# A change to a kernel

A Trainium2 kernel in Tile for eight cores. Each change is traced through the code before it is run; then its result is given, and at the end why.

## The inputs

From the reference program:

~~~python
D_MODEL = 4096
BATCH = 1
SEQ = 256
DEPTH = 1
CHUNK = 64
LEFT_CHUNKS = 8
BAND = LEFT_CHUNKS + 1
ATT_WIDTH = D_MODEL // 2
CONV_WIDTH = D_MODEL - ATT_WIDTH
N_HEADS = 16
HEAD_DIM = ATT_WIDTH // N_HEADS
MAX_REL = 256
CONV_K = 31
PLE_DIM = 256
EPS = 1e-6
NEG_INF = -1e30
IN_COLS = 4 * ATT_WIDTH + 3 * CONV_WIDTH
kernel_name = "hymba_chunked_attn_conformer_conv_block"
_drawn_inputs = setup_float32
def setup_float32(seed: int = 0) -> dict:
    key = jax.random.key(0)
    ks = jax.random.split(key, 20)
    n = jax.random.normal
    f = jnp.float32
    return {
        "x": n(ks[0], (BATCH, SEQ, D_MODEL), f),
        "p": n(ks[1], (DEPTH, BATCH, SEQ, PLE_DIM), f),
        "norm_in_g": 1.0 + 0.05 * n(ks[2], (DEPTH, D_MODEL), f),
        "w_in": n(ks[3], (DEPTH, D_MODEL, IN_COLS), f) * D_MODEL ** -0.5,
        "rel_table": 0.1 * n(ks[4], (DEPTH, N_HEADS, 2 * MAX_REL + 1), f),
        "w_dw": n(ks[5], (DEPTH, CONV_K, CONV_WIDTH), f) * CONV_K ** -0.5,
        "b_dw": 0.02 * n(ks[6], (DEPTH, CONV_WIDTH), f),
        "conv_ln_g": 1.0 + 0.05 * n(ks[7], (DEPTH, CONV_WIDTH), f),
        "conv_ln_b": 0.02 * n(ks[8], (DEPTH, CONV_WIDTH), f),
        "w_pw": n(ks[9], (DEPTH, CONV_WIDTH, CONV_WIDTH), f) * CONV_WIDTH ** -0.5,
        "b_pw": 0.02 * n(ks[10], (DEPTH, CONV_WIDTH), f),
        "attn_out_g": 1.0 + 0.05 * n(ks[11], (DEPTH, ATT_WIDTH), f),
        "conv_out_g": 1.0 + 0.05 * n(ks[12], (DEPTH, CONV_WIDTH), f),
        "w_out": n(ks[13], (DEPTH, D_MODEL, D_MODEL), f) * D_MODEL ** -0.5,
        "ple_norm_g": 1.0 + 0.05 * n(ks[14], (DEPTH, D_MODEL), f),
        "w_ple_gate": n(ks[15], (DEPTH, D_MODEL, D_MODEL), f) * D_MODEL ** -0.5,
        "b_ple_gate": 0.02 * n(ks[16], (DEPTH, D_MODEL), f),
        "w_ple": n(ks[17], (DEPTH, PLE_DIM, D_MODEL), f) * PLE_DIM ** -0.5,
        "final_g": 1.0 + 0.05 * n(ks[18], (D_MODEL,), f),
    }
def setup_float32(seed=0):
    import zlib
    import numpy as np
    out = dict(_drawn_inputs(seed))
    spreads = {}
    factors = {'b_dw': 3.814,
     'conv_ln_g': 2.827,
     'conv_ln_b': 8.0,
     'b_pw': 5.087,
     'attn_out_g': 3.434,
     'conv_out_g': 3.451,
     'ple_norm_g': 27.21,
     'b_ple_gate': 64.0}
    for name, (base, spread) in spreads.items():
        noise = np.random.default_rng([zlib.crc32(name.encode()), seed]).standard_normal(out[name].shape)
        drawn = base * np.exp(spread * noise) if base else spread * noise
        out[name] = __import__('jax').numpy.asarray(drawn.astype(out[name].dtype))
    for name, factor in factors.items():
        out[name] = (out[name] * factor).astype(out[name].dtype)
    return out
def setup_inputs():
    return {k: jnp.asarray(v).astype(jnp.bfloat16) for k, v in setup_float32(0).items()}
~~~

## The kernel

This version passes the check below.

~~~python
import concourse.bass as bass
import concourse.tile as tile
from concourse import mybir
from concourse.kernels.custom_comms.operand import DstId, remote_transfer
from concourse.libnrt import PhysicalAddress, get_dma_mask_from_physical, logical_to_physical_core_id
from concourse.masks import make_identity
BF = mybir.dt.bfloat16
F32 = mybir.dt.float32
AF = mybir.ActivationFunctionType
ALU = mybir.AluOpType
AX = mybir.AxisListType
ENG = mybir.EngineType
CORES = ("core_a", "core_b", "hbm")
EPS = 1e-6
NEG = -1e30
def input_shard_spec():
    return {
        "rel_table": (None, CORES, None),
        "w_dw": (None, None, CORES),
        "b_dw": (None, CORES),
        "conv_ln_g": (None, CORES),
        "conv_ln_b": (None, CORES),
        "w_pw": (None, None, CORES),
        "b_pw": (None, CORES),
        "attn_out_g": (None, CORES),
        "conv_out_g": (None, CORES),
        "w_out": (None, None, CORES),
        "ple_norm_g": (None, CORES),
        "w_ple_gate": (None, None, CORES),
        "b_ple_gate": (None, CORES),
        "w_ple": (None, None, CORES),
        "final_g": (CORES,),
    }
def kernel(tc: tile.TileContext, ins: dict, outs: list) -> None:
    nc = tc.nc
    out = outs[0]
    with (
        tc.sbuf_pool(name="const", bufs=1) as cp,
        tc.sbuf_pool(name="wgt", bufs=1) as wp,
        tc.sbuf_pool(name="work", bufs=1) as sb,
        tc.psum_pool(name="ps", bufs=1) as pp,
    ):
        _body(tc, nc, ins, out, cp, wp, sb, pp)
def _body(tc, nc, ins, out, cp, wp, sb, pp):
    x = ins["x"][0]
    w_in = ins["w_in"][0]
    pid = nc.sync.partition_id()
    def ct(shape, dt, name):
        return cp.tile(shape, dt, name=name, tag=name)
    def wt(shape, dt, name, tag=None, bufs=1):
        return sb.tile(shape, dt, name=name, tag=tag or name, bufs=bufs)
    def acc(name):
        return pp.tile([128, 512], F32, name=name, tag="acc", bufs=5)
    def trp(shape, dt, name):
        return pp.tile(shape, dt, name=name, tag="tr", bufs=3)
    def wchunk(shape, name):
        return wp.tile(shape, BF, name=name, tag="w", bufs=19)
    st_all = ct([128, 8, 4], F32, "st_all")
    s_full = ct([128, 8, 514], BF, "s_all")
    s_all = s_full[:, :, 0:512]
    ya_all = ct([128, 8, 516], BF, "ya_all")
    yc_all = ct([128, 8, 516], BF, "yc_all")
    h1_all = ct([128, 8, 514], BF, "h1_all")
    h_all = [s_full, h1_all]
    o_all = [ya_all[:], yc_all[:]]
    with (
        tc.manual_schedule(engines={ENG.PE, ENG.SP, ENG.DVE, ENG.Activation, ENG.Pool}),
        tc.collective(
            replica_groups=[list(range(8))],
            shared_outs=[t[:] for t in (st_all, s_full, ya_all, yc_all, h1_all)],
            sems=9,
        ) as cc,
    ):
        def exchange(i, dst, src):
            inc = cc.remote_dma_broadcast_einops(
                dst[:].bitcast(mybir.dt.uint16) if dst.dtype == BF else dst[:], src[:].bitcast(mybir.dt.uint16) if src.dtype == BF else src[:], remote_sem=cc.sems[i], repeat="R p f -> S p R f"
            )
            cc.wait_inc(cc.sems[i], inc, acquire=[dst[:]])
        vec0 = ct([32, 128], BF, "vec0")
        nc.scalar.dma_start(out=vec0[:], in_=ins["norm_in_g"][0].rearrange("(a b) -> a b", b=128))
        warm = ct([128, 512], BF, "warm")
        nc.vector.memset(warm[:], 0.0)
        wps = acc("warm_ps")
        for _ in range(6):
            nc.tensor.matmul(wps[:], lhsT=warm[:, 0:128], rhs=warm[:], start=True, stop=True)
        ident = ct([128, 128], BF, "ident")
        make_identity(nc, ident[:])
        xs, wa = [], []
        def load_g1(ci):
            xc = wt([128, 2, 512], BF, f"xs{ci}", "xs", 4)
            nc.sync.dma_start(out=xc[:], in_=x[:, ci * 512:(ci + 1) * 512].rearrange("(t p) k -> p t k", p=128))
            xs.append(xc)
            wc = wchunk([128, 4, 512], f"wa{ci}")
            for g in range(2):
                src = w_in[ci * 512:(ci + 1) * 512, bass.ds(pid * 256 + (8192 + 2048 * g), 256)]
                nc.sync.dma_start(out=wc[:, :, g * 256:(g + 1) * 256], in_=src.rearrange("(c p) n -> p c n", p=128))
            wa.append(wc)
        for ci in range(8):
            load_g1(ci)
        identf = ct([128, 128], F32, "identf")
        make_identity(nc, identf[:])
        antid = ct([128, 128], BF, "antid")
        nc.gpsimd.memset(antid[:], 0.0)
        nc.gpsimd.affine_select(out=antid[:], in_=antid[:], compare_op=ALU.not_equal, fill=1.0,
                                base=-127, pattern=[[1, 128]], channel_multiplier=1)
        onesf = ct([128, 128], F32, "onesf")
        nc.vector.memset(onesf[:], 1.0)
        onesb = ct([128, 1], BF, "onesb")
        nc.vector.memset(onesb[:], 1.0)
        mhalf = ct([128, 2], F32, "mhalf")
        nc.vector.memset(mhalf[:], -0.5)
        vec1 = ct([78, 128], BF, "vec1")
        nc.gpsimd.dma_start(out=vec1[0:62, :], in_=ins["w_dw"][0].rearrange("k (j p) -> (k j) p", p=128))
        row = 62
        vrow = {}
        for nm in ("b_dw", "conv_ln_g", "conv_ln_b", "b_pw", "attn_out_g", "conv_out_g", "ple_norm_g"):
            n = ins[nm].shape[1] // 128
            nc.gpsimd.dma_start(out=vec1[row:row + n, :], in_=ins[nm][0].rearrange("(a b) -> a b", b=128))
            vrow[nm] = row
            row += n
        hank = [ct([128, 256], BF, f"hank{h}") for h in range(2)]
        for h in range(2):
            base = ins["rel_table"][0, h:h + 1, 129:385]
            ap = bass.AP(base.tensor, base.offset, [[1, 128], [1, 256]])
            nc.gpsimd.dma_start(out=hank[h][:], in_=ap)
            nc.gpsimd.memset(hank[h][0:64, 0:64], NEG)
        p_sb = ct([128, 2, 256], BF, "p_sb")
        nc.gpsimd.dma_start(out=p_sb[:], in_=ins["p"][0, 0].rearrange("(t p) k -> p t k", p=128))
        b_bc = ct([128, 512], BF, "b_bc")
        nc.gpsimd.dma_start(out=b_bc[:], in_=ins["b_ple_gate"][0:1, :].broadcast_to([128, 512]))
        gf_bc = ct([128, 512], BF, "gf_bc")
        nc.gpsimd.dma_start(out=gf_bc[:], in_=ins["final_g"][:].unsqueeze(0).broadcast_to([128, 512]))
        def gate_dma(dma, behind):
            if behind is not None:
                tc.add_manual_dep(dma.ins, behind.ins.name, mybir.DependencyInfo(mybir.DependencyClass.Sync, mybir.DependencyReason.DATA),
                                  reason="the exchange goes first")
        def load_in(name, base, behind=None):
            tiles = []
            for c in range(4):
                t = wchunk([128, 8, 256], f"{name}{c}")
                src = w_in[c * 1024:(c + 1) * 1024, bass.ds(pid * 256 + base, 256)]
                gate_dma(nc.sync.dma_start(out=t[:], in_=src.rearrange("(c p) n -> p c n", p=128)), behind if c == 0 else None)
                tiles.append(t)
            return lambda kt: tiles[kt // 8][:, kt % 8, :]
        def load_512(name, w, cs, behind=None):
            for c in cs:
                t = wchunk([128, 4, 512], f"{name}{c}")
                gate_dma(nc.sync.dma_start(out=t[:], in_=w[c * 512:(c + 1) * 512, :].rearrange("(c p) n -> p c n", p=128)), behind if c == cs[0] else None)
                big[name].append(t)
        big = {"wo": [], "wg": []}
        wo = lambda kt: big["wo"][kt // 4][:, kt % 4, :]
        wg = lambda kt: big["wg"][kt // 4][:, kt % 4, :]
        wq = load_in("wq", 0)
        wk = load_in("wk", 2048)
        wv = load_in("wv", 4096)
        wza = load_in("wza", 6144)
        gin_ps = trp([128, 32], BF, "gin_ps")
        nc.tensor.transpose(gin_ps[:], vec0[:], ident[0:32, 0:32])
        gin = ct([128, 32], F32, "gin")
        nc.vector.tensor_copy(gin[:], gin_ps[:])
        xT = [ct([128, 256], BF, f"xT{k}") for k in range(32)]
        ssq = ct([128, 2, 8], F32, "ssq")
        def xpose(kt):
            ci, q = kt // 4, kt % 4
            tp = trp([128, 256], BF, f"xtp{kt}")
            for t in range(2):
                nc.tensor.transpose(tp[:, t * 128:(t + 1) * 128], xs[ci][:, t, q * 128:(q + 1) * 128], ident[:])
            nc.vector.tensor_scalar(out=xT[kt][:], in0=tp[:], scalar1=gin[:, kt:kt + 1], scalar2=None, op0=ALU.mult)
            if q == 0:
                for t in range(2):
                    jk = wt([128, 512], BF, f"sqj{kt}_{t}", "sqj", 2)
                    nc.scalar.activation(jk[:], xs[ci][:, t, :], AF.Square, accum_out=ssq[:, t, ci:ci + 1])
        def rsqrt_cols(name, ssum, n, width=2):
            ms = wt([128, width], F32, name + "_ms")
            nc.vector.tensor_scalar(out=ms[:], in0=ssum, scalar1=1.0 / n, scalar2=EPS, op0=ALU.mult, op1=ALU.add)
            r = wt([128, width], F32, name)
            nc.gpsimd.tensor_tensor(out=r[:], in0=ms[:], in1=mhalf[:, 0:width], op=ALU.pow)
            return r
        ag = [acc(f"ag{i}") for i in range(4)]
        for kt in range(34):
            if kt < 32:
                xpose(kt)
            if kt == 31:
                sx = wt([128, 2], F32, "sx")
                nc.vector.tensor_reduce(out=sx[:], in_=ssq[:], axis=AX.X, op=ALU.add)
                rx = rsqrt_cols("rx", sx[:], 4096)
                dgx = wt([128, 256], F32, "dgx")
                for t in range(2):
                    nc.vector.tensor_scalar(out=dgx[:, t * 128:(t + 1) * 128], in0=identf[:], scalar1=rx[:, t:t + 1], scalar2=None, op0=ALU.mult)
            k = kt - 2
            if k >= 0:
                for i in range(4):
                    nc.tensor.matmul(ag[i][:, 0:256], lhsT=wa[k // 4][:, k % 4, i * 128:(i + 1) * 128], rhs=xT[k][:],
                                     start=(k == 0), stop=(k == 31))
        rb_ps = trp([128, 256], F32, "rb_ps")
        nc.tensor.matmul(rb_ps[:], lhsT=onesf[:], rhs=dgx[:], start=True, stop=True)
        rb = ct([128, 256], F32, "rb")
        nc.vector.tensor_copy(rb[:], rb_ps[:])
        vec_ps = trp([128, 78], BF, "vec_ps")
        nc.tensor.transpose(vec_ps[:], vec1[:], ident[0:78, 0:78])
        vec = ct([128, 78], F32, "vec")
        nc.vector.tensor_copy(vec[:], vec_ps[:])
        hv = ct([128, 4], F32, "hv")
        r0 = vrow["conv_ln_g"]
        nc.vector.tensor_scalar(out=hv[:], in0=vec[:, r0:r0 + 4], scalar1=0.5, scalar2=None, op0=ALU.mult)
        def vcol(nm, j):
            return vec[:, vrow[nm] + j:vrow[nm] + j + 1]
        upad = ct([128, 2, 286], F32, "upad")
        nc.gpsimd.memset(upad[:, :, 0:30], 0.0)
        for j in (1, 0):
            gh = wt([128, 256], F32, f"gh{j}", "f1", 5)
            nc.vector.scalar_tensor_tensor(out=gh[:], in0=ag[2 + j][:, 0:256], scalar=0.5, in1=rb[:], op0=ALU.mult, op1=ALU.mult)
            th = wt([128, 256], F32, f"gth{j}", "th", 2)
            nc.scalar.activation(th[:], gh[:], AF.Tanh)
            ah = wt([128, 256], F32, f"ah{j}", "f1", 5)
            nc.vector.scalar_tensor_tensor(out=ah[:], in0=ag[j][:, 0:256], scalar=0.5, in1=rb[:], op0=ALU.mult, op1=ALU.mult)
            nc.vector.scalar_tensor_tensor(out=upad[:, j, 30:286], in0=th[:], scalar=1.0, in1=ah[:], op0=ALU.add, op1=ALU.mult)
        cacc = ct([128, 2, 256], F32, "cacc")
        cpool = ct([128, 256], F32, "cpool")
        ub = ct([128, 2, 256], BF, "ub")
        usq = ct([128, 2, 256], BF, "usq")
        cextra = ct([128, 256], F32, "cextra")
        cpool2 = ct([128, 256], F32, "cpool2")
        chains = [(0, cacc[:, 0, :], list(range(16))), (1, cacc[:, 1, :], list(range(11))), (0, cextra[:], list(range(16, 31)))]
        taps = []
        for i in range(16):
            for j, dst, ks in chains:
                if i < len(ks):
                    taps.append((j, dst, ks[i], i == 0))
        def run_taps(n):
            for j, dst, k, first in [taps.pop(0) for _ in range(min(n, len(taps)))]:
                src = upad[:, j, k:k + 256]
                w = vec[:, 2 * k + j:2 * k + j + 1]
                if k == 0:
                    nc.vector.tensor_scalar(out=dst, in0=src, scalar1=w, scalar2=vcol("b_dw", j), op0=ALU.mult, op1=ALU.add)
                elif first:
                    nc.vector.tensor_scalar(out=dst, in0=src, scalar1=w, scalar2=None, op0=ALU.mult)
                else:
                    nc.vector.scalar_tensor_tensor(out=dst, in0=src, scalar=w, in1=dst, op0=ALU.mult, op1=ALU.add)
        for k in range(11, 31):
            dst = cpool2 if k % 2 else cpool
            pr = dst if k < 13 else wt([128, 256], F32, f"pr{k}", "pr", 3)
            nc.scalar.activation(pr[:], upad[:, 1, k:k + 256], AF.Copy, scale=vec[:, 2 * k + 1:2 * k + 2])
            if k >= 13:
                nc.gpsimd.tensor_tensor(out=dst[:], in0=dst[:], in1=pr[:], op=ALU.add)
        nc.gpsimd.tensor_tensor(out=cpool[:], in0=cpool[:], in1=cpool2[:], op=ALU.add)
        run_taps(5)
        def proj_T(name, w, j):
            ps = acc(name)
            for kt in range(32):
                nc.tensor.matmul(ps[:, 0:256], lhsT=w(kt)[:, j * 128:(j + 1) * 128], rhs=xT[kt][:], start=(kt == 0), stop=(kt == 31))
            return ps
        qT, kT, v = [], [], []
        for j in range(2):
            ps = proj_T(f"q{j}", wq, j)
            t = ct([128, 256], BF, f"qT{j}")
            nc.vector.scalar_tensor_tensor(out=t[:], in0=ps[:, 0:256], scalar=128 ** -0.5, in1=rb[:], op0=ALU.mult, op1=ALU.mult)
            qT.append(t)
            run_taps(11)
        for j in range(2):
            ps = proj_T(f"k{j}", wk, j)
            t = ct([128, 256], BF, f"kT{j}")
            nc.vector.tensor_tensor(out=t[:], in0=ps[:, 0:256], in1=rb[:], op=ALU.mult)
            kT.append(t)
            run_taps(11)
        run_taps(100)
        nc.gpsimd.tensor_tensor(out=cacc[:, 1, :], in0=cacc[:, 1, :], in1=cpool[:], op=ALU.add)
        nc.scalar.copy(ub[:, 1, :], cacc[:, 1, :])
        nc.scalar.activation(usq[:, 1, :], cacc[:, 1, :], AF.Square)
        nc.vector.tensor_tensor(out=cacc[:, 0, :], in0=cacc[:, 0, :], in1=cextra[:], op=ALU.add)
        nc.vector.tensor_copy(ub[:, 0, :], cacc[:, 0, :])
        nc.scalar.activation(usq[:, 0, :], cacc[:, 0, :], AF.Square)
        def v_mm(t, ps, kts):
            for kt in kts:
                nc.tensor.matmul(ps[:, 0:256], lhsT=xT[kt][:, t * 128:(t + 1) * 128], rhs=wv(kt), start=(kt == 0), stop=(kt == 31))
        def v_out(t, ps):
            vt = ct([128, 256], BF, f"v{t}")
            nc.scalar.activation(vt[:], ps[:, 0:256], AF.Copy, scale=rx[:, t:t + 1])
            v.append(vt)
        vps = [acc("v0"), acc("v1")]
        v_mm(0, vps[0], range(32))
        v_mm(1, vps[1], range(12))
        st_ps = trp([128, 4], F32, "st_ps")
        for t in range(2):
            for i, src in enumerate((ub, usq)):
                for j in range(2):
                    nc.tensor.matmul(st_ps[:, 2 * i + t:2 * i + t + 1], lhsT=src[:, j, t * 128:(t + 1) * 128], rhs=onesb[:],
                                     start=(j == 0), stop=(j == 1))
        st = ct([128, 4], F32, "st")
        stcopy = nc.vector.tensor_copy(st[:], st_ps[:])
        exchange(0, st_all, st)
        wzc = load_in("wzc", 12288, behind=stcopy)
        wpw_t = []
        for c in range(2):
            t = wchunk([128, 8, 256], f"wpw{c}")
            nc.sync.dma_start(out=t[:], in_=ins["w_pw"][0, c * 1024:(c + 1) * 1024, :].rearrange("(c p) n -> p c n", p=128))
            wpw_t.append(t)
        wpw = lambda kt: wpw_t[kt // 8][:, kt % 8, :]
        v_mm(1, vps[1], range(12, 32))
        v_out(0, vps[0])
        v_out(1, vps[1])
        pT_ps = trp([128, 512], BF, "pT_ps")
        for c in range(2):
            for t in range(2):
                nc.tensor.transpose(pT_ps[:, c * 256 + t * 128:c * 256 + (t + 1) * 128], p_sb[:, t, c * 128:(c + 1) * 128], ident[:])
        pT = ct([128, 512], BF, "pT")
        nc.scalar.copy(pT[:], pT_ps[:])
        tot = wt([128, 4], F32, "lntot")
        nc.vector.tensor_reduce(out=tot[:], in_=st_all[:].rearrange("p r c -> p c r"), axis=AX.X, op=ALU.add)
        mean = wt([128, 2], F32, "lnmean")
        nc.vector.tensor_scalar(out=mean[:], in0=tot[:, 0:2], scalar1=1.0 / 2048, scalar2=None, op0=ALU.mult)
        nmsq = wt([128, 2], F32, "lnnmsq")
        nc.vector.scalar_tensor_tensor(out=nmsq[:], in0=mean[:], scalar=-2048.0, in1=mean[:], op0=ALU.mult, op1=ALU.mult)
        vs = wt([128, 2], F32, "lnvs")
        nc.vector.tensor_tensor(out=vs[:], in0=tot[:, 2:4], in1=nmsq[:], op=ALU.add)
        nc.vector.tensor_scalar(out=vs[:], in0=vs[:], scalar1=0.0, scalar2=None, op0=ALU.max)
        rl = rsqrt_cols("rl", vs[:], 2048)
        nmr = wt([128, 2], F32, "lnnmr")
        nc.vector.scalar_tensor_tensor(out=nmr[:], in0=mean[:], scalar=-1.0, in1=rl[:], op0=ALU.mult, op1=ALU.mult)
        dgl = wt([128, 512], F32, "dgl")
        for t in range(2):
            nc.vector.tensor_scalar(out=dgl[:, t * 128:(t + 1) * 128], in0=identf[:], scalar1=rl[:, t:t + 1], scalar2=None, op0=ALU.mult)
            nc.vector.tensor_scalar(out=dgl[:, 256 + t * 128:256 + (t + 1) * 128], in0=identf[:], scalar1=nmr[:, t:t + 1], scalar2=None, op0=ALU.mult)
        P, sps, nms = {}, {}, {}
        for h in range(2):
            for t in range(2):
                n = 128 * (t + 1)
                sp = acc(f"s{h}{t}")
                nc.tensor.matmul(sp[:, 0:n], lhsT=qT[h][:, t * 128:(t + 1) * 128], rhs=kT[h][:, 0:n], start=True, stop=False)
                if t == 1:
                    nc.tensor.matmul(sp[:, 0:128], lhsT=hank[h][:, 128:256], rhs=antid[:], start=False, stop=False)
                nc.tensor.matmul(sp[:, n - 128:n], lhsT=hank[h][:, 0:128], rhs=antid[:], start=False, stop=True)
                nm = wt([128, 1], F32, f"nm{h}{t}", "nm", 4)
                nc.vector.tensor_reduce(out=nm[:], in_=sp[:, 0:n], axis=AX.X, op=ALU.max, negate=True)
                sps[h, t], nms[h, t] = sp, nm
        def softmax(h):
            for t in range(2):
                n = 128 * (t + 1)
                pe = wt([128, 256], BF, f"pe{h}{t}", "pe", 4)
                sm = wt([128, 1], F32, f"sm{h}{t}", "sm", 4)
                nc.scalar.activation(pe[:, 0:n], sps[h, t][:, 0:n], AF.Exp, bias=nms[h, t][:], accum_out=sm[:])
                rs = wt([128, 1], F32, f"rs{h}{t}", "rs", 4)
                nc.vector.reciprocal(rs[:], sm[:])
                pn = wt([128, 256], BF, f"pn{h}{t}", "pn", 4)
                nc.vector.tensor_scalar(out=pn[:, 0:n], in0=pe[:, 0:n], scalar1=rs[:], scalar2=None, op0=ALU.mult)
                P[h, t] = pn
        def gated_z(name, w, j, g):
            ps = proj_T(f"{name}{j}", w, j)
            zh = wt([128, 256], F32, f"{name}zh{j}", "f1", 5)
            nc.vector.scalar_tensor_tensor(out=zh[:], in0=ps[:, 0:256], scalar=0.5, in1=rb[:], op0=ALU.mult, op1=ALU.mult)
            th = wt([128, 256], F32, f"{name}th{j}", "th", 2)
            nc.scalar.activation(th[:], zh[:], AF.Tanh)
            zg = wt([128, 256], F32, f"{name}zg{j}", "f1", 5)
            nc.vector.tensor_scalar(out=zg[:], in0=zh[:], scalar1=vcol(g, j), scalar2=None, op0=ALU.mult)
            z = ct([128, 256], F32, f"{name}z{j}")
            nc.vector.scalar_tensor_tensor(out=z[:], in0=th[:], scalar=1.0, in1=zg[:], op0=ALU.add, op1=ALU.mult)
            return z
        def out_message(name, pairs, dst_all, slot, z, bias):
            msg = ct([128, 516], BF, f"msg_{name}")
            sq = wt([128, 512], BF, f"sq_{name}")
            for j, ps in enumerate(pairs):
                cs = slice(j * 256, (j + 1) * 256)
                if bias is None:
                    nc.scalar.activation(sq[:, cs], ps[:, 0:256], AF.Square)
                    nc.vector.tensor_tensor(out=msg[:, cs], in0=ps[:, 0:256], in1=z[j][:], op=ALU.mult)
                else:
                    nc.scalar.activation(sq[:, cs], ps[:, 0:256], AF.Square, bias=vcol(bias, j))
                    nc.vector.scalar_tensor_tensor(out=msg[:, cs], in0=ps[:, 0:256], scalar=vcol(bias, j), in1=z[j][:], op0=ALU.add, op1=ALU.mult)
            return msg, sq
        def send_message(name, msg, sq, dst_all, slot):
            sp = trp([128, 2], F32, f"sps_{name}")
            for t in range(2):
                for j in range(2):
                    nc.tensor.matmul(sp[:, t:t + 1], lhsT=sq[:, j * 256 + t * 128:j * 256 + (t + 1) * 128], rhs=onesb[:],
                                     start=(j == 0), stop=(j == 1))
            done = nc.vector.tensor_copy(msg[:, 512:516].bitcast(F32), sp[:])
            exchange(slot, dst_all, msg)
            return done
        softmax(0)
        softmax(1)
        za = [gated_z("za", wza, 0, "attn_out_g")]
        ln_ps = trp([128, 512], F32, "ln_ps")
        nc.tensor.matmul(ln_ps[:], lhsT=onesf[:], rhs=dgl[:], start=True, stop=True)
        s_loc = ct([128, 512], BF, "s_loc")
        for j in range(2):
            un = wt([128, 256], F32, f"un{j}", "f1", 5)
            nc.vector.tensor_tensor(out=un[:], in0=cacc[:, j, :], in1=ln_ps[:, 0:256], op=ALU.mult)
            un2 = wt([128, 256], F32, f"uns{j}", "f1", 5)
            nc.vector.tensor_tensor(out=un2[:], in0=un[:], in1=ln_ps[:, 256:512], op=ALU.add)
            vh = wt([128, 256], F32, f"vh{j}", "f1", 5)
            nc.vector.tensor_scalar(out=vh[:], in0=un2[:], scalar1=hv[:, j:j + 1], scalar2=hv[:, 2 + j:3 + j], op0=ALU.mult, op1=ALU.add)
            th = wt([128, 256], F32, f"lth{j}", "th", 2)
            nc.scalar.activation(th[:], vh[:], AF.Tanh)
            sdone = nc.vector.scalar_tensor_tensor(out=s_loc[:, j * 256:(j + 1) * 256], in0=th[:], scalar=1.0, in1=vh[:], op0=ALU.add, op1=ALU.mult)
        exchange(1, s_all, s_loc)
        load_512("wo", ins["w_out"][0], range(8), behind=sdone)
        wple = ct([128, 2, 512], BF, "wple")
        nc.sync.dma_start(out=wple[:], in_=ins["w_ple"][0].rearrange("(c p) n -> p c n", p=128))
        xloc = ct([128, 2, 512], BF, "xloc")
        nc.sync.dma_start(out=xloc[:], in_=x[:, bass.ds(pid * 512, 512)].rearrange("(t p) k -> p t k", p=128))
        load_512("wg", ins["w_ple_gate"][0], range(1))
        PT = {}
        for h in range(2):
            tp = trp([128, 384], BF, f"ptp{h}")
            nc.tensor.transpose(tp[:, 0:128], P[h, 0][:, 0:128], ident[:])
            nc.tensor.transpose(tp[:, 128:256], P[h, 1][:, 0:128], ident[:])
            nc.tensor.transpose(tp[:, 256:384], P[h, 1][:, 128:256], ident[:])
            t_ = wt([128, 384], BF, f"pt{h}", "pt", 2)
            nc.scalar.copy(t_[:], tp[:])
            PT[h] = t_
        za.append(gated_z("za", wza, 1, "attn_out_g"))
        O = []
        for h in range(2):
            ps = acc(f"o{h}")
            vh_ = [v[k][:, h * 128:(h + 1) * 128] for k in range(2)]
            nc.tensor.matmul(ps[:, 0:128], lhsT=vh_[0], rhs=PT[h][:, 0:128], start=True, stop=True)
            nc.tensor.matmul(ps[:, 128:256], lhsT=vh_[0], rhs=PT[h][:, 128:256], start=True, stop=False)
            nc.tensor.matmul(ps[:, 128:256], lhsT=vh_[1], rhs=PT[h][:, 256:384], start=False, stop=True)
            O.append(ps)
        amsg, asq = out_message("a", O, ya_all, 2, za, None)
        zc = [gated_z("zc", wzc, 0, "conv_out_g")]
        send_message("a", amsg, asq, ya_all, 2)
        zc.append(gated_z("zc", wzc, 1, "conv_out_g"))
        C = []
        for j in range(2):
            ps = acc(f"pw{j}")
            for kt in range(16):
                nc.tensor.matmul(ps[:, 0:256], lhsT=wpw(kt)[:, j * 128:(j + 1) * 128], rhs=s_all[:, kt // 2, (kt % 2) * 256:(kt % 2 + 1) * 256],
                                 start=(kt == 0), stop=(kt == 15))
            C.append(ps)
        cmsg, csq = out_message("c", C, yc_all, 3, zc, "b_pw")
        def out_proj(name, src, t, k0, ps=None, kts=range(16)):
            ps = ps or acc(name)
            for kt in kts:
                o = (kt % 2) * 256 + t * 128
                nc.tensor.matmul(ps[:], lhsT=src[:, kt // 2, o:o + 128], rhs=wo(k0 + kt), start=(kt == 0), stop=(kt == 15))
            return ps
        def msg_rstd(name, src):
            s = wt([128, 2], F32, name + "_s")
            nc.vector.tensor_reduce(out=s[:], in_=src[:, :, 512:516].bitcast(F32).rearrange("p r c -> p c r"), axis=AX.X, op=ALU.add)
            return rsqrt_cols(name, s[:], 2048)
        ra = msg_rstd("ra", ya_all)
        PA0 = out_proj("pa0", ya_all, 0, 0, kts=range(4))
        cdone = send_message("c", cmsg, csq, yc_all, 3)
        load_512("wg", ins["w_ple_gate"][0], range(1, 8), behind=cdone)
        out_proj("pa0", ya_all, 0, 0, PA0, range(4, 16))
        PA1 = out_proj("pa1", ya_all, 1, 0, kts=range(6))
        rc = msg_rstd("rc", yc_all)
        hb, hmsg = [], []
        def h_first(t, PA):
            t1 = wt([128, 512], F32, f"h1_{t}", "big", 4)
            nc.vector.scalar_tensor_tensor(out=t1[:], in0=PA[:], scalar=ra[:, t:t + 1], in1=xloc[:, t, :], op0=ALU.mult, op1=ALU.add)
            return t1
        def h_second(t, PC, t1):
            b = ct([128, 512], BF, f"hb{t}")
            nc.vector.scalar_tensor_tensor(out=b[:], in0=PC[:], scalar=rc[:, t:t + 1], in1=t1[:], op0=ALU.mult, op1=ALU.add)
            hb.append(b)
            m = ct([128, 514], BF, f"hmsg{t}")
            jk = wt([128, 512], BF, f"hj{t}", "sqj", 2)
            nc.scalar.activation(jk[:], b[:], AF.Square, accum_out=m[:, 512:514].bitcast(F32))
            hmsg.append(m)
        def h_send(t):
            tp = trp([128, 512], BF, f"htp{t}")
            for j in range(4):
                cs = slice(j * 128, (j + 1) * 128)
                nc.tensor.transpose(tp[:, cs], hb[t][:, cs], ident[:])
            for j in range(4):
                cs = slice(j * 128, (j + 1) * 128)
                nc.vector.tensor_scalar(out=hmsg[t][:, cs], in0=tp[:, cs], scalar1=vcol("ple_norm_g", j), scalar2=None, op0=ALU.mult)
            exchange(4 + t, h_all[t], hmsg[t])
        t10 = h_first(0, PA0)
        PC0 = out_proj("pc0", yc_all, 0, 16)
        h_second(0, PC0, t10)
        out_proj("pa1", ya_all, 1, 0, PA1, range(6, 16))
        t11 = h_first(1, PA1)
        h_send(0)
        PC1 = out_proj("pc1", yc_all, 1, 16)
        h_second(1, PC1, t11)
        ple = []
        for t in range(2):
            ps = acc(f"ple{t}")
            for c in range(2):
                nc.tensor.matmul(ps[:], lhsT=pT[:, c * 256 + t * 128:c * 256 + (t + 1) * 128], rhs=wple[:, c, :], start=(c == 0), stop=(c == 1))
            e = ct([128, 512], F32, f"ple{t}")
            nc.scalar.activation(e[:], ps[:], AF.Copy, scale=0.5)
            ple.append(e)
        def gate_mm(t, c, ps, kts):
            for kt in kts:
                j = kt % 4
                nc.tensor.matmul(ps[:, 0:256], lhsT=h_all[t][:, kt // 4, j * 128:(j + 1) * 128], rhs=wg(kt)[:, c * 256:(c + 1) * 256],
                                 start=(kt == 0), stop=(kt == 31))
        def rh_of(t):
            s = wt([128, 1], F32, f"rh{t}_s")
            nc.vector.tensor_reduce(out=s[:], in_=h_all[t][:, :, 512:514].bitcast(F32).rearrange("p r c -> p c r"), axis=AX.X, op=ALU.add)
            return rsqrt_cols(f"rh{t}", s[:], 4096, 1)
        omsg = [ct([128, 516], BF, f"omsg{t}") for t in range(2)]
        def gate(t, c, ps, rh):
            cs = slice(c * 256, (c + 1) * 256)
            n = f"{t}{c}"
            gp = wt([128, 256], F32, f"gp{n}", "f1", 5)
            nc.vector.scalar_tensor_tensor(out=gp[:], in0=ps[:, 0:256], scalar=rh[:], in1=b_bc[:, cs], op0=ALU.mult, op1=ALU.add)
            th = wt([128, 256], F32, f"gt{n}", "th", 2)
            nc.scalar.activation(th[:], gp[:], AF.Tanh, scale=0.5)
            t2 = wt([128, 256], F32, f"t2{n}", "f1", 5)
            nc.vector.scalar_tensor_tensor(out=t2[:], in0=th[:], scalar=1.0, in1=ple[t][:, cs], op0=ALU.add, op1=ALU.mult)
            h2 = wt([128, 256], F32, f"h2{n}", "f1", 5)
            nc.vector.tensor_tensor(out=h2[:], in0=t2[:], in1=hb[t][:, cs], op=ALU.add)
            m = omsg[t]
            jk = wt([128, 512], BF, f"oj{n}", "sqj", 2)
            nc.scalar.activation(jk[:, 0:256], h2[:], AF.Square, accum_out=m[:, 512 + 2 * c:514 + 2 * c].bitcast(F32))
            nc.vector.tensor_tensor(out=m[:, cs], in0=h2[:], in1=gf_bc[:, cs], op=ALU.mult)
        def send_out(t, lo, hi, slot):
            dst, src = o_all[t].bitcast(mybir.dt.uint16), omsg[t][:].bitcast(mybir.dt.uint16)
            for arm in tc.SwitchCoreId([ENG.Pool], n=256):
                me = arm.logical % 8
                chip = [logical_to_physical_core_id(arm.logical - me + r, arm.node_id_4 & 1, trn_type="TRN2") for r in range(8)]
                to = PhysicalAddress.from_phys(chip[0])
                cc.remote_dma_fused([remote_transfer(
                    dst_ids=[DstId(rid=to.rid, pnc=to.pnc)], dma_engine_mask=get_dma_mask_from_physical(chip[me], chip[0]),
                    remote_sem=cc.sems[slot].sem, src=src[:, lo:hi], dst=dst[:, me, lo:hi])])
                if me == 0:
                    arrivals = sum(bin(get_dma_mask_from_physical(c, chip[0])).count("1") for c in chip)
                    cc.wait_inc(cc.sems[slot], arrivals, acquire=[o_all[t][:, :, lo:hi]])
        def finish(t, pieces):
            s = wt([128, 1], F32, f"rf{t}_s")
            nc.vector.tensor_reduce(out=s[:], in_=o_all[t][:, :, 512:516].bitcast(F32), axis=AX.XY, op=ALU.add)
            rf = rsqrt_cols(f"rf{t}", s[:], 4096, 1)
            obs = [wchunk([128, 4, 512], f"ob{t}_{i}") for i in range(2)]
            for q in range(4):
                rs_ = slice(q * 2, q * 2 + 2)
                os_ = slice((q % 2) * 2, (q % 2) * 2 + 2)
                dst, src = obs[q // 2][:, os_, :], o_all[t][:, rs_, 0:512]
                if pieces[q] == "v":
                    nc.vector.tensor_scalar(out=dst, in0=src, scalar1=rf[:], scalar2=None, op0=ALU.mult)
                else:
                    nc.scalar.activation(dst, src, AF.Copy, scale=rf[:])
                nc.sync.dma_start(out=out[0, t * 128:(t + 1) * 128, q * 1024:(q + 1) * 1024], in_=dst)
        G0 = [acc("g00"), acc("g01")]
        gate_mm(0, 0, G0[0], range(0, 20))
        h_send(1)
        rh0 = rh_of(0)
        gate_mm(0, 0, G0[0], range(20, 32))
        gate(0, 0, G0[0], rh0)
        rh1 = rh_of(1)
        gate_mm(0, 1, G0[1], range(32))
        gate(0, 1, G0[1], rh0)
        send_out(0, 0, 516, 6)
        G1 = [acc("g10"), acc("g11")]
        gate_mm(1, 0, G1[0], range(32))
        finish(0, "vava")
        gate(1, 0, G1[0], rh1)
        send_out(1, 0, 256, 7)
        gate_mm(1, 1, G1[1], range(32))
        gate(1, 1, G1[1], rh1)
        send_out(1, 256, 516, 8)
        finish(1, "vava")
~~~

## The check

Each version is built for the chip and then run in the instruction-level simulator with its race detector on. The run must end, and the outputs must be finite and agree with the reference within bounds. A version can fail by a data race, a semaphore race, a deadlock, NaN or inf, wrong values, a read of memory that it has not written, or a refusal by the build. The simulator fills memory that was never written with NaN and refuses most reads of bytes that still belong to an earlier tile. Tile gives a tile its slot at its first write; tiles of one tag take their slots in the order in which the code first writes them, while other ready work may be reordered; a deadlock over slots is found when the kernel is built. The race detector takes semaphore waits and drains, with what follows from them, as order. Queue order serves between TensorE's matmuls and transposes, except in the row-tile case below; on another engine it does not order a compute instruction's write after an earlier compute instruction's read, whatever the distance. It also counts as data races, when nothing orders them, two engines on one PSUM bank and 32-partition quadrant, reads included; two matmuls from different row tiles of one tiling mode into one bank and quadrant; and two Pool instructions in which different Q7 cores both read or both write the same 16 partitions, the cores being counted from each operand's start partition. A wait on an engine's compute instruction covers its earlier compute instructions. Most reads of SBUF or PSUM bytes last written under another tensor's name are refused, padding included.

## Change 1, to the kernel above

~~~diff
--- before.py
+++ after.py
@@ -58,16 +58,18 @@
     st_all = ct([128, 8, 4], F32, "st_all")
     s_full = ct([128, 8, 514], BF, "s_all")
     s_all = s_full[:, :, 0:512]
-    ya_all = ct([128, 8, 516], BF, "ya_all")
-    yc_all = ct([128, 8, 516], BF, "yc_all")
+    ya_full = ct([128, 8, 518], BF, "ya_all")
+    ya_all = ya_full[:, :, 0:516]
+    yc_full = ct([128, 8, 518], BF, "yc_all")
+    yc_all = yc_full[:, :, 0:516]
     h1_all = ct([128, 8, 514], BF, "h1_all")
     h_all = [s_full, h1_all]
-    o_all = [ya_all[:], yc_all[:]]
+    o_all = [ya_full[:], yc_full[:]]
     with (
         tc.manual_schedule(engines={ENG.PE, ENG.SP, ENG.DVE, ENG.Activation, ENG.Pool}),
         tc.collective(
             replica_groups=[list(range(8))],
-            shared_outs=[t[:] for t in (st_all, s_full, ya_all, yc_all, h1_all)],
+            shared_outs=[t[:] for t in (st_all, s_full, ya_full, yc_full, h1_all)],
             sems=9,
         ) as cc,
     ):
@@ -86,23 +88,31 @@
         ident = ct([128, 128], BF, "ident")
         make_identity(nc, ident[:])
         xs, wa = [], []
-        def load_g1(ci):
+        def load_x(ci):
             xc = wt([128, 2, 512], BF, f"xs{ci}", "xs", 4)
-            nc.sync.dma_start(out=xc[:], in_=x[:, ci * 512:(ci + 1) * 512].rearrange("(t p) k -> p t k", p=128))
+            for lo, hi in ((0, 256), (256, 512)) if ci == 0 else ((0, 512),):
+                nc.sync.dma_start(out=xc[:, :, lo:hi], in_=x[:, ci * 512 + lo:ci * 512 + hi].rearrange("(t p) k -> p t k", p=128))
             xs.append(xc)
+        def load_wa(ci):
             wc = wchunk([128, 4, 512], f"wa{ci}")
             for g in range(2):
                 src = w_in[ci * 512:(ci + 1) * 512, bass.ds(pid * 256 + (8192 + 2048 * g), 256)]
                 nc.sync.dma_start(out=wc[:, :, g * 256:(g + 1) * 256], in_=src.rearrange("(c p) n -> p c n", p=128))
             wa.append(wc)
-        for ci in range(8):
-            load_g1(ci)
+        load_x(0)
+        load_x(1)
+        load_wa(0)
+        load_wa(1)
+        for ci in range(2, 8):
+            load_x(ci)
+            load_wa(ci)
         identf = ct([128, 128], F32, "identf")
         make_identity(nc, identf[:])
         antid = ct([128, 128], BF, "antid")
         nc.gpsimd.memset(antid[:], 0.0)
         nc.gpsimd.affine_select(out=antid[:], in_=antid[:], compare_op=ALU.not_equal, fill=1.0,
                                 base=-127, pattern=[[1, 128]], channel_multiplier=1)
+        nc.gpsimd.memset(yc_full[:, :, 516:518], 0.0)
         onesf = ct([128, 128], F32, "onesf")
         nc.vector.memset(onesf[:], 1.0)
         onesb = ct([128, 1], BF, "onesb")
@@ -296,6 +306,7 @@
             nc.sync.dma_start(out=t[:], in_=ins["w_pw"][0, c * 1024:(c + 1) * 1024, :].rearrange("(c p) n -> p c n", p=128))
             wpw_t.append(t)
         wpw = lambda kt: wpw_t[kt // 8][:, kt % 8, :]
+        load_512("wo", ins["w_out"][0], range(2))
         v_mm(1, vps[1], range(12, 32))
         v_out(0, vps[0])
         v_out(1, vps[1])
@@ -393,12 +404,7 @@
             nc.scalar.activation(th[:], vh[:], AF.Tanh)
             sdone = nc.vector.scalar_tensor_tensor(out=s_loc[:, j * 256:(j + 1) * 256], in0=th[:], scalar=1.0, in1=vh[:], op0=ALU.add, op1=ALU.mult)
         exchange(1, s_all, s_loc)
-        load_512("wo", ins["w_out"][0], range(8), behind=sdone)
-        wple = ct([128, 2, 512], BF, "wple")
-        nc.sync.dma_start(out=wple[:], in_=ins["w_ple"][0].rearrange("(c p) n -> p c n", p=128))
-        xloc = ct([128, 2, 512], BF, "xloc")
-        nc.sync.dma_start(out=xloc[:], in_=x[:, bass.ds(pid * 512, 512)].rearrange("(t p) k -> p t k", p=128))
-        load_512("wg", ins["w_ple_gate"][0], range(1))
+        load_512("wo", ins["w_out"][0], range(2, 4), behind=sdone)
         PT = {}
         for h in range(2):
             tp = trp([128, 384], BF, f"ptp{h}")
@@ -419,7 +425,11 @@
             O.append(ps)
         amsg, asq = out_message("a", O, ya_all, 2, za, None)
         zc = [gated_z("zc", wzc, 0, "conv_out_g")]
-        send_message("a", amsg, asq, ya_all, 2)
+        adone = send_message("a", amsg, asq, ya_all, 2)
+        load_512("wo", ins["w_out"][0], range(4, 5), behind=adone)
+        xloc = ct([128, 2, 512], BF, "xloc")
+        nc.sync.dma_start(out=xloc[:], in_=x[:, bass.ds(pid * 512, 512)].rearrange("(t p) k -> p t k", p=128))
+        load_512("wo", ins["w_out"][0], range(5, 7))
         zc.append(gated_z("zc", wzc, 1, "conv_out_g"))
         C = []
         for j in range(2):
@@ -442,7 +452,10 @@
         ra = msg_rstd("ra", ya_all)
         PA0 = out_proj("pa0", ya_all, 0, 0, kts=range(4))
         cdone = send_message("c", cmsg, csq, yc_all, 3)
-        load_512("wg", ins["w_ple_gate"][0], range(1, 8), behind=cdone)
+        load_512("wo", ins["w_out"][0], range(7, 8), behind=cdone)
+        wple = ct([128, 2, 512], BF, "wple")
+        nc.sync.dma_start(out=wple[:], in_=ins["w_ple"][0].rearrange("(c p) n -> p c n", p=128))
+        load_512("wg", ins["w_ple_gate"][0], range(6))
         out_proj("pa0", ya_all, 0, 0, PA0, range(4, 16))
         PA1 = out_proj("pa1", ya_all, 1, 0, kts=range(6))
         rc = msg_rstd("rc", yc_all)
@@ -466,14 +479,16 @@
                 nc.tensor.transpose(tp[:, cs], hb[t][:, cs], ident[:])
             for j in range(4):
                 cs = slice(j * 128, (j + 1) * 128)
-                nc.vector.tensor_scalar(out=hmsg[t][:, cs], in0=tp[:, cs], scalar1=vcol("ple_norm_g", j), scalar2=None, op0=ALU.mult)
+                last = nc.vector.tensor_scalar(out=hmsg[t][:, cs], in0=tp[:, cs], scalar1=vcol("ple_norm_g", j), scalar2=None, op0=ALU.mult)
             exchange(4 + t, h_all[t], hmsg[t])
+            return last
         t10 = h_first(0, PA0)
         PC0 = out_proj("pc0", yc_all, 0, 16)
         h_second(0, PC0, t10)
         out_proj("pa1", ya_all, 1, 0, PA1, range(6, 16))
         t11 = h_first(1, PA1)
-        h_send(0)
+        hdone = h_send(0)
+        load_512("wg", ins["w_ple_gate"][0], range(6, 8), behind=hdone)
         PC1 = out_proj("pc1", yc_all, 1, 16)
         h_second(1, PC1, t11)
         ple = []
@@ -484,31 +499,33 @@
             e = ct([128, 512], F32, f"ple{t}")
             nc.scalar.activation(e[:], ps[:], AF.Copy, scale=0.5)
             ple.append(e)
-        def gate_mm(t, c, ps, kts):
+        def gate_mm(t, cs, ps, kts):
             for kt in kts:
                 j = kt % 4
-                nc.tensor.matmul(ps[:, 0:256], lhsT=h_all[t][:, kt // 4, j * 128:(j + 1) * 128], rhs=wg(kt)[:, c * 256:(c + 1) * 256],
+                nc.tensor.matmul(ps[:, 0:cs.stop - cs.start], lhsT=h_all[t][:, kt // 4, j * 128:(j + 1) * 128], rhs=wg(kt)[:, cs],
                                  start=(kt == 0), stop=(kt == 31))
         def rh_of(t):
             s = wt([128, 1], F32, f"rh{t}_s")
             nc.vector.tensor_reduce(out=s[:], in_=h_all[t][:, :, 512:514].bitcast(F32).rearrange("p r c -> p c r"), axis=AX.X, op=ALU.add)
             return rsqrt_cols(f"rh{t}", s[:], 4096, 1)
-        omsg = [ct([128, 516], BF, f"omsg{t}") for t in range(2)]
+        omsg = [ct([128, 518], BF, f"omsg{t}") for t in range(2)]
+        cols = [[slice(0, 256), slice(256, 512)], [slice(0, 256), slice(256, 384), slice(384, 512)]]
         def gate(t, c, ps, rh):
-            cs = slice(c * 256, (c + 1) * 256)
+            cs = cols[t][c]
+            w = cs.stop - cs.start
             n = f"{t}{c}"
             gp = wt([128, 256], F32, f"gp{n}", "f1", 5)
-            nc.vector.scalar_tensor_tensor(out=gp[:], in0=ps[:, 0:256], scalar=rh[:], in1=b_bc[:, cs], op0=ALU.mult, op1=ALU.add)
+            nc.vector.scalar_tensor_tensor(out=gp[:, 0:w], in0=ps[:, 0:w], scalar=rh[:], in1=b_bc[:, cs], op0=ALU.mult, op1=ALU.add)
             th = wt([128, 256], F32, f"gt{n}", "th", 2)
-            nc.scalar.activation(th[:], gp[:], AF.Tanh, scale=0.5)
+            nc.scalar.activation(th[:, 0:w], gp[:, 0:w], AF.Tanh, scale=0.5)
             t2 = wt([128, 256], F32, f"t2{n}", "f1", 5)
-            nc.vector.scalar_tensor_tensor(out=t2[:], in0=th[:], scalar=1.0, in1=ple[t][:, cs], op0=ALU.add, op1=ALU.mult)
+            nc.vector.scalar_tensor_tensor(out=t2[:, 0:w], in0=th[:, 0:w], scalar=1.0, in1=ple[t][:, cs], op0=ALU.add, op1=ALU.mult)
             h2 = wt([128, 256], F32, f"h2{n}", "f1", 5)
-            nc.vector.tensor_tensor(out=h2[:], in0=t2[:], in1=hb[t][:, cs], op=ALU.add)
+            nc.vector.tensor_tensor(out=h2[:, 0:w], in0=t2[:, 0:w], in1=hb[t][:, cs], op=ALU.add)
             m = omsg[t]
             jk = wt([128, 512], BF, f"oj{n}", "sqj", 2)
-            nc.scalar.activation(jk[:, 0:256], h2[:], AF.Square, accum_out=m[:, 512 + 2 * c:514 + 2 * c].bitcast(F32))
-            nc.vector.tensor_tensor(out=m[:, cs], in0=h2[:], in1=gf_bc[:, cs], op=ALU.mult)
+            nc.scalar.activation(jk[:, 0:w], h2[:, 0:w], AF.Square, accum_out=m[:, 512 + 2 * c:514 + 2 * c].bitcast(F32))
+            return nc.vector.tensor_tensor(out=m[:, cs], in0=h2[:, 0:w], in1=gf_bc[:, cs], op=ALU.mult)
         def send_out(t, lo, hi, slot):
             dst, src = o_all[t].bitcast(mybir.dt.uint16), omsg[t][:].bitcast(mybir.dt.uint16)
             for arm in tc.SwitchCoreId([ENG.Pool], n=256):
@@ -521,36 +538,45 @@
                 if me == 0:
                     arrivals = sum(bin(get_dma_mask_from_physical(c, chip[0])).count("1") for c in chip)
                     cc.wait_inc(cc.sems[slot], arrivals, acquire=[o_all[t][:, :, lo:hi]])
-        def finish(t, pieces):
+        def final_rstd(t):
             s = wt([128, 1], F32, f"rf{t}_s")
-            nc.vector.tensor_reduce(out=s[:], in_=o_all[t][:, :, 512:516].bitcast(F32), axis=AX.XY, op=ALU.add)
-            rf = rsqrt_cols(f"rf{t}", s[:], 4096, 1)
-            obs = [wchunk([128, 4, 512], f"ob{t}_{i}") for i in range(2)]
-            for q in range(4):
-                rs_ = slice(q * 2, q * 2 + 2)
-                os_ = slice((q % 2) * 2, (q % 2) * 2 + 2)
-                dst, src = obs[q // 2][:, os_, :], o_all[t][:, rs_, 0:512]
-                if pieces[q] == "v":
-                    nc.vector.tensor_scalar(out=dst, in0=src, scalar1=rf[:], scalar2=None, op0=ALU.mult)
-                else:
-                    nc.scalar.activation(dst, src, AF.Copy, scale=rf[:])
-                nc.sync.dma_start(out=out[0, t * 128:(t + 1) * 128, q * 1024:(q + 1) * 1024], in_=dst)
+            nc.vector.tensor_reduce(out=s[:], in_=o_all[t][:, :, 512:512 + 2 * len(cols[t])].bitcast(F32), axis=AX.XY, op=ALU.add)
+            return rsqrt_cols(f"rf{t}", s[:], 4096, 1)
+        def final_store(t, rf, eng, r0, nr, behind=None):
+            ob = wchunk([128, 4, 512], f"ob{t}_{r0}")
+            dst, src = ob[:, 0:nr, :], o_all[t][:, r0:r0 + nr, 0:512]
+            if eng == "a":
+                nc.scalar.activation(dst, src, AF.Copy, scale=rf[:])
+            else:
+                (nc.vector if eng == "v" else nc.gpsimd).tensor_scalar(out=dst, in0=src, scalar1=rf[:], scalar2=None, op0=ALU.mult)
+            gate_dma(nc.sync.dma_start(out=out[0, t * 128:(t + 1) * 128, r0 * 512:(r0 + nr) * 512], in_=dst), behind)
         G0 = [acc("g00"), acc("g01")]
-        gate_mm(0, 0, G0[0], range(0, 20))
+        gate_mm(0, cols[0][0], G0[0], range(0, 20))
         h_send(1)
         rh0 = rh_of(0)
-        gate_mm(0, 0, G0[0], range(20, 32))
+        gate_mm(0, cols[0][0], G0[0], range(20, 32))
         gate(0, 0, G0[0], rh0)
         rh1 = rh_of(1)
-        gate_mm(0, 1, G0[1], range(32))
+        gate_mm(0, cols[0][1], G0[1], range(32))
         gate(0, 1, G0[1], rh0)
         send_out(0, 0, 516, 6)
-        G1 = [acc("g10"), acc("g11")]
-        gate_mm(1, 0, G1[0], range(32))
-        finish(0, "vava")
+        G1 = [acc(f"g1{c}") for c in range(3)]
+        gate_mm(1, cols[1][0], G1[0], range(32))
         gate(1, 0, G1[0], rh1)
         send_out(1, 0, 256, 7)
-        gate_mm(1, 1, G1[1], range(32))
+        rf0 = final_rstd(0)
+        final_store(0, rf0, "v", 0, 2)
+        final_store(0, rf0, "a", 2, 2)
+        gate_mm(1, cols[1][1], G1[1], range(32))
         gate(1, 1, G1[1], rh1)
-        send_out(1, 256, 516, 8)
-        finish(1, "vava")
+        gate_mm(1, cols[1][2], G1[2], range(32))
+        odone = gate(1, 2, G1[2], rh1)
+        send_out(1, 256, 518, 8)
+        final_store(0, rf0, "v", 4, 2, odone)
+        final_store(0, rf0, "a", 6, 2)
+        rf1 = final_rstd(1)
+        final_store(1, rf1, "v", 0, 1)
+        final_store(1, rf1, "v", 1, 2)
+        final_store(1, rf1, "a", 3, 2)
+        final_store(1, rf1, "v", 5, 2)
+        final_store(1, rf1, "v", 7, 1)
~~~

### Trace

1. The hunks, in order.
 - `ya_full`, `yc_full` become 518 columns wide, and `ya_all`, `yc_all` become views 0:516. `o_all` and `shared_outs` take the full tiles.
 - `load_x` and `load_wa` split `load_g1`. `xs0` comes in two DMAs, with order x0, x1, wa0, wa1, then pairs.
 - A Pool memset is added on `yc_full[:, :, 516:518]`.
 - The `wo`, `xloc`, `wple` and `wg` loads move on SP, gated by `sdone`, `adone`, `cdone`, `hdone`. The tag of `wo` and `wg` is `w`, 19 slots.
 - `h_send` returns its last DVE instruction.
 - `gate_mm` and `gate` take column slices. `omsg` is 518 wide, and t=1 has three pieces (256, 128, 128) with three `acc` banks.
 - `finish` becomes `final_rstd` and `final_store`, with nine `ob` tiles. Slot 8 carries 256:518, and the order of the tail changes.

2. Views in `exchange`. `exchange(2, ya_all, amsg)` now passes a view: 516 columns in rows of 518. `dst[:]`, `dst.dtype` and `bitcast(uint16)` are applied to it, and `s_all` (512 of 514) takes exactly that route in `exchange(1, s_all, s_loc)`. The source message is [128, 516], so widths agree. In `msg_rstd`, `src[:, :, 512:516].bitcast(F32)` has row step 518, which is 259 words, and start 512, which is 256 words. Both are whole.

3. Are columns 516:518 read before they are written? For t=0, slot 6 sends `0:516`, and `final_rstd(0)` reads `512:512 + 2*2` = 512:516, so `ya_full` 516:518 and `omsg[0]` 516:518 are never read. For t=1, `accum_out=m[:, 512 + 2*c:514 + 2*c]` gives 512:514, 514:516 and 516:518 for c = 0, 1, 2. The column writes cover 0:256, 256:384 and 384:512. Slot 7 sends 0:256 after c=0, and slot 8 sends 256:518 after c=2. Every sent byte is written under `omsg1`. `final_rstd(1)` reads 512:518, three fp32 per sender, after the acquire `o_all[t][:, :, lo:hi]` of slot 8.

4. Can a remote slot 8 write meet the local memset of `yc_full[:, :, 516:518]` unordered? The memset is on Pool, ahead of the Pool `pow` in `rsqrt_cols("rx", ...)`. DVE waits for that result to form `dgx`, and a wait on a Pool compute instruction covers its earlier compute instructions. `dgx` leads to `rb`, `upad`, `cacc`, `st` and `exchange(0, ...)`, which every peer must receive long before its gate. The memset therefore precedes any peer's slot 8 write. As an operand it is an SBUF write from partition 0 over 128 partitions, so each Q7 core stays on its own sixteen.

5. Remote writes into reused buffers. Slot 6 into `ya_full` on this core follows a peer's gate, which needs this core's exchange 4. That message comes from transposes issued after the PA1 matmuls, and the Trainium skill's TensorE page states that matmuls complete in program order. Slots 7 and 8 into `yc_full` need this core's exchange 5, built from `hb[1]`, hence from PC1 and `rc`. The reads of the old contents are finished in both cases.

6. First loads. SP order: x0a, x0b, x1, wa0, wa1, x2, wa2, x3, wa3, x4... Does `xs4` block anything that its release needs? Tag `xs` has 4 slots, so `xs4` waits for `xs0`: transposes kt 0..3 and the Square at kt=0. PE reaches kt=3 after the matmul for k=0, which needs only wa0. `xs5` waits for kt=7, behind k=4 with wa1; `xs7` waits for kt=15, behind k=12 with wa3. All these were issued earlier. `xs0`'s halves are disjoint, and both are written before the Square that reads the whole row.

7. Tag `w`, numbered by first write: wa 0–7, wq 8–11, wk 12–15, wv 16–19, wza 20–23, wzc 24–27, wpw 28–29, wo0–7 30–37, wg0–7 38–45, ob 46–54. Tile n takes the slot of n−19.
 - wo0 and wo1 (30, 31) take wq3 and wk0, done after the q and k projections, which precede the v work on PE.
 - wo2, wo3 and wo4 take wk1, wk2, wk3; wo5, wo6 and wo7 take wv0, wv1, wv2.
 - wg0–5 take wv3, wza0–3 and wzc0, finished by `zc` j=1, ahead of `cdone`. wg6 and wg7 take wzc1 and wzc2.
 - ob 46–54 take wzc3, wpw0–1 and wo0–5, all idle after PC1.
 No slot waits on work that follows it.

8. Gates on SP, tested for a cycle. `adone` needs sps_a, after za, O and zc j=0; wza and wzc come earlier on SP. `cdone` follows the first four PA0 matmuls on PE, which need wo0 and exchange 2. `hdone` needs the transposes of `h_send(0)`, behind PC0 (wo4–7) and PA1 (wo0–3), plus `xloc` for `hb[0]`; wo7 and `xloc` stand ahead of wg6 on SP. wg6 and wg7 are used for kt 24..31, after `h_send(0)`. `big["wo"]` is appended in order 0..7, and wo7 is traced before `PC0`, so `wo(31)` indexes an existing tile.

9. PSUM. First writes of `acc` run pa0, pa1, pc0, pc1, ple0, ple1, g00, g01, g10, g11, g12 over 5 slots. g10 takes pc1's bank, g11 ple0's, g12 ple1's; their readers `h_second` and the `ple` copies come earlier. Each group has its own bank, so `start` at kt=0 clears nobody else's bits. 5 + 3 `tr` banks make 8.

10. Three gates. For c=1, `ps[:, 0:128]` meets `b_bc[:, 256:384]`, and `ple`, `hb` and `gf_bc` use the same slice; c=2 uses 384:512. `f1` is reached at index 12 for gp12, which takes index 7 (t2 of gate 10), already consumed. Partial tiles are read only over 0:w. ACT's accumulator writes and DVE's column writes in `omsg` are disjoint bytes.

11. The tail across cores. Could the rf0 `pow` sit on Pool behind a wait that needs it? Pool sends slot 7 after gate(1,0), which needs PE and DVE work issued before `final_rstd(0)`. Every core sends slot 7 without rf0, so even a blocking wait completes. Slot 8 needs gates (1,1) and (1,2), behind the first two stores' scaling, which need rf0 only. rf1 follows slot 8. `odone` precedes its gated DMA. No loop.

12. Stores and bytes. t=0 covers rows 0–1, 2–3, 4–5, 6–7; t=1 covers 0, 1–2, 3–4, 5–6, 7. Each of the eight rows appears once. `ob` is read exactly over `0:nr`. Names `ob0_0`..`ob1_7` are distinct. No call uses the Pool branch.

13. Space. `w` is 19 × 4096 = 77,824. Const tiles padded to 32 bytes sum to about 93,568 before the change, and work tiles to about 40,704. The total is 212,096; the two wide tiles add 64 bytes and `omsg` stays inside 1,056 each, giving 212,160. The SBUF page of the Trainium skill gives about 208 KiB usable. It fits, with about 650 bytes left.

14. Alignment of slot 6–8 rows: step 1036 bytes, uint16 elements, start 512 or 0. The SBUF page asks only for element alignment, and `h1_all` already receives rows at a 1028-byte step.

15. Weighing. No fault was found. The riskiest new access is the slot 8 write into `yc_full` 516:518 over the memset, closed by the Pool order before rx and the chain to `exchange(0, st_all, st)`. The remaining doubt lies in the unseen internals of `remote_dma_fused` and in the narrow space margin. The forecast is a pass.

Verdict before the run: it passes the check (chance of passing: 86 in 100).

### Result

The version passed the check.

## Why change 1 passed

A near version read memory that it had not written, or went out of bounds:

~~~text
concourse.bass_interp.WorkerFailure: Worker process crashed during simulation: 2 (exit code 1), 3 (exit code 1), 4 (exit code 1), 5 (exit code 1), 6 (exit code 1), 7 (exit code 1), 8 (exit code 1)
Worker 2 raised RuntimeError: Attempt to read data for sbuf tensor yc_all_111 (id: 9) accessed memory that's partially uninitialized
(The other workers' errors are in this exception's `raised`, and on stderr.)
~~~

From that version to this one:

~~~diff
--- before.py
+++ after.py
@@ -113,4 +113,5 @@
         nc.gpsimd.affine_select(out=antid[:], in_=antid[:], compare_op=ALU.not_equal, fill=1.0,
                                 base=-127, pattern=[[1, 128]], channel_multiplier=1)
+        nc.gpsimd.memset(yc_full[:, :, 516:518], 0.0)
         onesf = ct([128, 128], F32, "onesf")
         nc.vector.memset(onesf[:], 1.0)
~~~

The fragile place is `final_rstd(1)`. It now reads `512:512 + 2 * len(cols[t])`, which is 512:518 of `yc_full`, on every core. `send_out` addresses one receiver only: `to = PhysicalAddress.from_phys(chip[0])`, and `wait_inc` sits under `if me == 0`. So slot 8 fills 256:518 on core 0 alone. `wait_inc` only announces a count; `final_rstd(1)` stands after the join of the arms, which raises the other seven cores to the largest total announced, so their read goes ahead although nothing has arrived. On the other seven cores, exchange 3 wrote `yc_all`, columns 0:516, and no arrival ever writes 516:518.

There the only writer is `nc.gpsimd.memset(yc_full[:, :, 516:518], 0.0)`. With it those cores sum finite stale statistics plus zeros.

The near version differs by that line alone. Its message names `yc_all_111` as partially uninitialized, and seven workers, 2 to 8, crash. Core 0 being worker 1 is likely; the message does not name the instruction. The deciding rule, that unwritten memory may as a rule not be read, comes from the check and the message.

Before the change the read was 512:516, which exchange 3 had written on all cores. On core 0 the memset precedes the arrivals: it stands on Pool ahead of the `rx` pow, which leads through `dgx` to `exchange(0, st_all, st)`. That core 0's output is the one compared is likely, not printed.

The trace in hindsight. The forecast was right, but the deciding read was closed by a wrong cause. Step 3 is false: `final_rstd(1)` "reads 512:518, three fp32 per sender, after the acquire"; that holds on core 0 only, and on seven of eight cores no sender delivers anything through slots 7 and 8, so the acquire there stands for no data. Step 4 treated the memset as a race hazard only and missed that it is the sole writer there. Step 5's "into `ya_full` on this core" likewise applies to core 0 alone.

Recounted and sound: the `w` slots (46 to 54 for `ob`), the `f1` index 12 onto 7, the eight PSUM banks, and 212,160 of about 212,800 bytes. The pass settles the doubts of step 15 about `remote_dma_fused` and space in the simulator.

To carry over. When a change widens a buffer that a point-to-point send fills, read the destination id and list, core by core, who writes the new columns before code that every core runs reads them.
